# A change to a kernel

A Trainium2 kernel in raw Bass. Each change is traced through the code before it is run; then its result is given, and at the end why.

## The inputs

From the reference program:

~~~python
D_MODEL = 2048
BATCH = 1
SEQ = 512
DEPTH = 2
DEC_BATCH = 8
DEC_SEQ = 4
PAST_LEN = 512
PAGE_SIZE = 128
F32 = jnp.float32
GROUP_W = D_MODEL // 4
RET_HEADS = 4
RET_DV = GROUP_W // RET_HEADS
RET_DK = RET_DV // 2
RET_CHUNK = 128
SB_HEADS = 4
SB_HD = GROUP_W // SB_HEADS
SB_BLOCK = 128
DSA_HEADS = 4
DSA_HD = GROUP_W // DSA_HEADS
IDX_HEADS = 8
IDX_HD = 64
DSA_TOPK_MAX = 256
DSA_BLOCK = 128
DSA_CACHE_W = 2 * DSA_HD + IDX_HD
RW_HD = 64
RW_HEADS = GROUP_W // RW_HD
RW_DECAY_LORA = 96
RW_A_LORA = 96
SHIFT_W = 3 * GROUP_W + RW_DECAY_LORA + RW_A_LORA
RW_LN_EPS = 64e-5
NORM_EPS = 1e-6
ROPE_BASE = 10000.0
IN_COLS = sum(n for _, n in COL_SIZES)
kernel_name = 'hybrid_ret_sb_dsa_rwkv7_step'
_drawn_inputs = setup_inputs
def setup_inputs(seed: int = 0) -> dict:
    key = jax.random.key(seed)
    ks = jax.random.split(key, 24)
    n_pages = PAST_LEN // PAGE_SIZE
    n_used = DEC_BATCH * n_pages
    n_pool = n_used + max(1, n_used // 4)
    nrm = lambda k, s, sc: sc * jax.random.normal(k, s, F32)
    x_prompt = nrm(ks[0], (BATCH, SEQ, D_MODEL), 1.0)
    x_sample = nrm(ks[1], (DEC_BATCH, DEC_SEQ, D_MODEL), 1.0)
    cache_sb_kv = nrm(ks[2], (DEPTH, n_pool, PAGE_SIZE, 2, SB_HEADS, SB_HD), 1.0)
    cache_dsa = nrm(ks[3], (DEPTH, n_pool, PAGE_SIZE, DSA_CACHE_W), 1.0)
    state_ret = nrm(ks[4], (DEPTH, DEC_BATCH, RET_HEADS, RET_DK, RET_DV), 0.5)
    state_wkv = nrm(ks[5], (DEPTH, DEC_BATCH, RW_HEADS, RW_HD, RW_HD), 0.3)
    state_shift = nrm(ks[6], (DEPTH, DEC_BATCH, SHIFT_W), 1.0)
    page_table = jax.random.permutation(ks[7], n_pool)[:n_used].reshape(DEC_BATCH, n_pages).astype(jnp.int32)
    norm_g = 1.0 + nrm(ks[8], (DEPTH, D_MODEL), 0.02)
    w_in = nrm(ks[9], (DEPTH, D_MODEL, IN_COLS), D_MODEL ** -0.5)
    shift_mu = jax.random.uniform(ks[10], (DEPTH, SHIFT_W), F32)
    rw_w0 = jax.random.uniform(ks[11], (DEPTH, GROUP_W), F32, -3.0, 0.0)
    rw_w2 = nrm(ks[12], (DEPTH, RW_DECAY_LORA, GROUP_W), 0.5 * RW_DECAY_LORA ** -0.5)
    rw_a0 = nrm(ks[13], (DEPTH, GROUP_W), 0.1)
    rw_a2 = nrm(ks[14], (DEPTH, RW_A_LORA, GROUP_W), 0.5 * RW_A_LORA ** -0.5)
    rw_kk = 0.85 + nrm(ks[15], (DEPTH, GROUP_W), 0.05)
    rw_ka = 1.0 + nrm(ks[16], (DEPTH, GROUP_W), 0.05)
    rw_rk = nrm(ks[17], (DEPTH, RW_HEADS, RW_HD), 0.1)
    rw_lnx_w = 1.0 + nrm(ks[18], (DEPTH, GROUP_W), 0.02)
    rw_lnx_b = nrm(ks[19], (DEPTH, GROUP_W), 0.01)
    w_out = nrm(ks[20], (DEPTH, D_MODEL, D_MODEL), D_MODEL ** -0.5)
    final_g = 1.0 + nrm(ks[21], (D_MODEL,), 0.02)
    return {'x_prompt': x_prompt, 'x_sample': x_sample, 'cache_sb_kv': cache_sb_kv, 'cache_dsa': cache_dsa,
            'state_ret': state_ret, 'state_wkv': state_wkv, 'state_shift': state_shift, 'page_table': page_table,
            'norm_g': norm_g, 'w_in': w_in, 'shift_mu': shift_mu, 'rw_w0': rw_w0, 'rw_w2': rw_w2,
            'rw_a0': rw_a0, 'rw_a2': rw_a2, 'rw_kk': rw_kk, 'rw_ka': rw_ka, 'rw_rk': rw_rk,
            'rw_lnx_w': rw_lnx_w, 'rw_lnx_b': rw_lnx_b, 'w_out': w_out, 'final_g': final_g}
def setup_inputs(seed=0):
    import zlib
    import numpy as np
    out = dict(_drawn_inputs(seed))
    spreads = {}
    factors = {'rw_kk': 3.144, 'rw_lnx_w': 6.727, 'rw_lnx_b': 24.228, 'final_g': 7.618}
    for name, (base, spread) in spreads.items():
        noise = np.random.default_rng([zlib.crc32(name.encode()), seed]).standard_normal(out[name].shape)
        drawn = base * np.exp(spread * noise) if base else spread * noise
        out[name] = jnp.asarray(drawn.astype(out[name].dtype))
    for name, factor in factors.items():
        out[name] = (out[name] * factor).astype(out[name].dtype)
    return out
~~~

## The kernel

This version passes the check below. Parts that the changes do not touch are left out, as marked.

~~~python
from contextlib import ExitStack, contextmanager
import numpy as np
import concourse.bass as bass
from concourse import mybir
F32 = mybir.dt.float32
F32R = mybir.dt.float32r
I32 = mybir.dt.int32
ALU = mybir.AluOpType
ACT = mybir.ActivationFunctionType
AX = mybir.AxisListType
P = 128
D = 2048
KT = D // P
# ... lines 14 to 18 left out
NT = NP + NS
# ... lines 20 to 49 left out
    at, parts = {}, []
# ... lines 51 to 54 left out
        at[name] = (sum(x.shape[1] for x in parts), a.shape[1])
# ... lines 56 to 65 left out
    same = t[:, None] // DS == t[None] // DS
# ... lines 67 to 102 left out
class Steps:
    def __init__(self, engine, sem):
        self.engine, self.sem, self.n = engine, sem, 0
# ... lines 106 to 109 left out
    def wait(self):
        self.engine.wait_ge(self.sem, self.n)
# ... lines 112 to 114 left out
class Loads:
    def __init__(self, engine, sem):
        self.engine, self.sem, self.n = engine, sem, 0
    def __call__(self, out, in_):
        self.n += 16
        self.engine.dma_start(out, in_).then_inc(self.sem, 16)
    def wait(self):
        self.engine.wait_ge(self.sem, self.n)
# ... lines 123 to 176 left out
def turn(nc, k, name, jobs):
    turned, kept_v, kept_s = k.signals[:3]
    R = 4
    with ExitStack() as ctx:
        _, ps = scope(nc, ctx)
        banks = ps(f"{name}_banks", [P, R, 512])
        with stage(nc, k.signals) as block:
# ... lines 184 to 195 left out
            def copies(engine, copy, kept, odd):
                for n, (_, outs) in enumerate(jobs):
                    if n % 2 != odd:
                        continue
                    engine.wait_ge(turned, n + 1)
                    for m, (view, dst) in enumerate(outs):
                        last = copy(dst, view(banks[:, n % R, :]))
                    last.then_inc(kept, 1)
            @block.vector
            def _(dve):
                copies(dve, dve.tensor_copy, kept_v, 0)
            @block.scalar
            def _(act):
                copies(act, act.copy, kept_s, 1)
HALF_K = KT // 2
HALF_N = NT // 2
def split_pair(sb, name):
    return sb(f"{name}_hi", [P, KT, NT], F32R), sb(f"{name}_lo", [P, KT, NT], F32R)
# ... lines 214 to 217 left out
def project(nc, k, l, name, weights, tiles, source, keep, gates=(), due=None):
    product_ready, kept_a, kept_v, rounded, parted, used, opened, stepped = k.signals[:8]
# ... lines 220 to 227 left out
    with ExitStack() as ctx:
        _, ps = scope(nc, ctx)
        psum = ps(f"{name}_psum", [P, 2, 2, 512])
        with stage(nc, k.signals) as block:
            @block.sync
            def _(sp):
                store = Loads(sp, stored)
                def store_tile(i):
                    sp.wait_ge(kept_v, i + 1)
                    store(x_rows(k)[:, i, :], k.xT[:, i, :])
                for u in range(pieces):
                    if keep is None and u % 2 == 0 and u >= 8:
                        store_tile(u // 2 - 4)
                    if keep is None and u % 8 == 3:
                        part = slice(u // 8 * KT // 4, (u // 8 + 1) * KT // 4)
                        sp.dma_start(k.xT[:, part, :], x_rows(k)[:, part, :]).then_inc(x_arrived[u // 8], 16)
                    col, width, twice = tiles[u // 2]
                    half = slice(HALF_K * (u % 2), HALF_K * (u % 2) + HALF_K)
                    if u >= 4:
                        sp.wait_ge(parted, u - 3)
# ... lines 248 to 262 left out
            def _(pe):
                for i in range(len(tiles)):
# ... lines 265 to 267 left out
                    for u in (2 * i, 2 * i + 1):
                        pe.wait_ge(parted, u + 1)
                        for t in range(HALF_K):
                            f = HALF_K * (u % 2) + t
                            first, last_k = f == 0, f == KT - 1
# ... lines 273 to 280 left out
                def _(pool):
                    for i in range(4):
                        mix = k.mixT[:, due[0] + i, :]
                        pool.tensor_tensor(mix, mix, k.ft[:, due[1] + i, :], ALU.mult).then_inc(gated, 1)
            def slots_free(engine, i):
                if due is not None and i == 0:
                    engine.wait_ge(gated, 4)
            def piece_free(engine, u):
                if u >= 3:
                    v = u - 3
                    engine.wait_ge(used if v % 2 == 0 else product_ready, v // 2 + 1)
            @block.scalar
            def _(act):
                def round_piece(u):
                    act.wait_ge(loaded[u % 4], arrived[u])
                    piece_free(act, u)
                    act.copy(k.w_hi[:, u % 3, :, :], k.raw[:, u % 4, :, :]).then_inc(rounded, 1)
                for u in range(3):
                    round_piece(u)
                for i in range(len(tiles)):
                    for u in (2 * i + 3, 2 * i + 4):
                        if u == 2 * i + 4:
                            act.wait_ge(product_ready, i + 1)
                            if keep is not None:
                                slots_free(act, i)
                                act.copy(keep[:, slots[i], 0:HALF_N], psum[:, i % 2, 0, 0:HALF_N]).then_inc(kept_a, 1)
# ... lines 307 to 315 left out
            def _(dve):
                step = Steps(dve, stepped)
                def part_piece(u):
                    dve.wait_ge(rounded, u + 1)
                    piece_free(dve, u)
                    dve.tensor_tensor(k.w_lo[:, u % 3, :, :], k.raw[:, u % 4, :, :], k.w_hi[:, u % 3, :, :], ALU.subtract).then_inc(parted, 1)
# ... lines 322 to 329 left out
                for i in range(len(tiles)):
                    for u in (2 * i + 3, 2 * i + 4):
                        if u == 2 * i + 4:
# ... lines 333 to 336 left out
                            else:
                                if i % (KT // 4) == 0:
                                    dve.wait_ge(x_arrived[i // (KT // 4)], 16)
                                for c, kept in ((0, kept_a), (1, kept_v)):
                                    x = k.xT[:, i, HALF_N * c:HALF_N * c + HALF_N]
                                    dve.tensor_tensor(x, x, psum[:, i % 2, c, 0:HALF_N], ALU.add).then_inc(kept, 1)
                        if u < pieces:
                            part_piece(u)
                        if u == 2 * i + 4 and 0 <= i - 1 < len(gates):
                            silu(i - 1)
def project_group(nc, k, l, name, tiles, gates, due):
    project(nc, k, l, name, k.w_in, [(*t, t == (4864, 64)) for t in tiles], k.h, k.ft, gates, due)
def project_out(nc, k, l):
    with ExitStack() as ctx:
        sb, _ = scope(nc, ctx)
        hi, lo = split_pair(sb, "mix")
        rounded, = k.signals[:1]
        with stage(nc, k.signals) as block:
            @block.scalar
            def _(act):
                for t in range(KT):
                    act.copy(hi[:, t, :], k.mixT[:, t, :]).then_inc(rounded, 1)
            def rest(engine, tiles):
                for t in tiles:
                    engine.wait_ge(rounded, t + 1)
                    engine.tensor_tensor(lo[:, t, :], k.mixT[:, t, :], hi[:, t, :], ALU.subtract)
            @block.vector
            def _(dve):
                rest(dve, [t for t in range(KT) if t % 3 != 1])
            @block.gpsimd
            def _(pool):
                rest(pool, range(1, KT, 3))
        weight_buffers(k, "out", sb)
        project(nc, k, l, "out", k.w_out, [(P * i, P, False) for i in range(KT)], (hi, lo), None)
def turn_x(nc, k, rows):
    jobs = []
    for a in range(TT):
        n = P if a < QB else NS
        for q in range(4):
            jobs.append(([rows[0:n, a, P * (4 * q + i):P * (4 * q + i + 1)] for i in range(4)],
                         [(lambda b, n=n: b[:, 0:4 * n].rearrange("p (i t) -> p i t", t=n), k.xT[:, 4 * q:4 * q + 4, a * P:a * P + n])]))
# ... lines 378 to 384 stand in the diff
        sq = sb(f"{name}_sq", [P, 2, NT])
        rs = sb(f"{name}_rs", [P, NT])
        sums = ps(f"{name}_sums", [P, 2, 512])
        pair = isinstance(out, tuple)
        with stage(nc, k.signals) as block:
            @block.sync
            def _(sp):
                for i in range(4):
                    part = slice(i * KT // 4, (i + 1) * KT // 4)
                    sp.dma_start(k.xT[:, part, :], x_rows(k)[:, part, :]).then_inc(arrived[i], 16)
            @block.scalar
            def _(act):
                for t in range(KT):
                    if t % (KT // 4) == 0:
                        act.wait_ge(arrived[t // (KT // 4)], 16)
                    if t >= 2:
                        act.wait_ge(summed, t - 1)
                    act.activation(sq[:, t % 2, :], k.xT[:, t, :], ACT.Square).then_inc(squared, 1)
                act.wait_ge(scaled, 2)
# ... lines 404 to 410 stand in the diff
                    pe.wait_ge(squared, t + 1)
                    pe.matmul(sums[:, 0, :], k.c("ones"), sq[:, t % 2, 0:NP], start=(t == 0), stop=(t == KT - 1))
# ... lines 413 to 438 stand in the diff
        rows = sb("prm_rows", [PRM_ROWS, P])
        loaded, cleared = k.signals[:2]
        with stage(nc, k.signals) as block:
            @block.vector
            def _(dve):
                dve.memset(rows[:, :], 0.0).then_inc(cleared, 1)
            @block.sync
            def _(sp):
                sp.wait_ge(cleared, 1)
                load = Loads(sp, loaded)
                def full(row, ap, n):
                    load(rows[row:row + n, :], ap[bass.ds(l, 1)].rearrange("a (n p) -> (a n) p", p=P))
                full(ROW_G, k.norm_g, KT)
                for row, ap in ((ROW_W0, k.rw_w0), (ROW_A0, k.rw_a0), (ROW_KK, k.rw_kk), (ROW_KA, k.rw_ka),
                                (ROW_LNW, k.rw_lnx_w), (ROW_LNB, k.rw_lnx_b)):
                    full(row, ap, 4)
                load(rows[ROW_RK:ROW_RK + 4, :], k.rw_rk[bass.ds(l, 1)].rearrange("a (j h) d -> (a j) (h d)", h=2))
                mu = k.shift_mu[bass.ds(l, 1)]
                for first, col, n in ((0, 0, 4), (5, 608, 8)):
                    load(rows[ROW_MU + first:ROW_MU + first + n, :], mu[:, col:col + P * n].rearrange("a (n p) -> (a n) p", p=P))
                for slot, col in ((4, 512), (13, 1632)):
                    load(rows[ROW_MU + slot:ROW_MU + slot + 1, 0:LORA], mu[:, col:col + LORA])
                load.wait()
        turn(nc, k, "prm", [([rows[:, :]], [(lambda b: b[:, 0:PRM_ROWS], k.prm[:, :])])])
def x_rows(k):
    return k.x_spill.rearrange("p (k t) -> p k t", t=NT)
def store_x(nc, k):
    stored, = k.signals[:1]
    with stage(nc, k.signals) as block:
        @block.sync
        def _(sp):
            store = Loads(sp, stored)
            store(x_rows(k), k.xT[:, :, :])
            store.wait()
def store_y(nc, k):
    with ExitStack() as ctx:
        sb, _ = scope(nc, ctx)
        rows = sb("fg_rows", [KT, P])
        fg = sb("fg", [P, KT])
        yT = sb("yT", [P, KT, NT])
# ... lines 479 to 482 left out
            def _(sp):
                sp.dma_start(rows[:, :], k.final_g.rearrange("(n p) -> n p", p=P)).then_inc(moved, 16)
                sp.wait_ge(moved, 16)
        turn(nc, k, "fgt", [([rows[:, :]], [(lambda b: b[:, 0:KT], fg[:, :])])])
# ... lines 487 to 495 left out
            def _(sp):
                store = Loads(sp, moved)
                store(k.y_prompt.rearrange("b (a p) d -> p (b a) d", p=P), y[:, 0:QB, :])
                store(k.y_sample.rearrange("b t d -> (b t) d"), y[0:NS, QB, :])
                store.wait()
# ... lines 501 to 503 left out
        def _(dve):
            for i in range(3):
                dve.tensor_tensor(k.mixT[:, first + i, :], k.mixT[:, first + i, :], k.ft[:, g + i, :], ALU.mult)
        @block.gpsimd
        def _(pool):
            pool.tensor_tensor(k.mixT[:, first + 3, :], k.mixT[:, first + 3, :], k.ft[:, g + 3, :], ALU.mult)
def tokens(a):
    return (P, slice(a * P, a * P + P)) if a < QB else (NS, slice(NP, NT))
def side_by_side(n, width):
    return lambda b: b[:, 0:width * n].rearrange("p (i t) -> p i t", t=n)
def retention(nc, k, l):
    ft = k.ft
    with ExitStack() as ctx:
        sb, ps = scope(nc, ctx)
        qk = sb("ret_qk", [P, TT, 512])
        v = sb("ret_v", [P, TT, 512])
        rot = sb("ret_rot", [P, TT, 512])
        tmp = sb("ret_tmp", [P, TT, 4, 32])
        state = sb("ret_state", [P, 2, 2 * P])
        state_s = sb("ret_state_s", [P, NB, 2, P])
        qdz = sb("ret_qdz", [P, 2, 2, NS])
        qT, qdT, kz = ft[:, 0:2, :], ft[:, 2:4, :], ft[:, 4:8, :]
        jobs = []
        for a in range(TT):
            n, cols = tokens(a)
            jobs.append(([ft[:, s, cols] for s in range(4)], [(lambda b, n=n: b[0:n, :], qk[0:n, a, :])]))
            jobs.append(([ft[:, s, cols] for s in range(4, 8)], [(lambda b, n=n: b[0:n, :], v[0:n, a, :])]))
        turn(nc, k, "ret_in", jobs)
        turned, loaded = k.signals[:2]
        with stage(nc, k.signals) as block:
            @block.sync
            def _(sp):
                load = Loads(sp, loaded)
                for s in range(NB):
                    for par in range(2):
# ... lines 539 to 549 stand in the diff
                    w = a1 - a0
                    for part, (cos, sin) in enumerate((("cos", "sin"), ("cosk", "sink"))):
                        def halves(t):
                            h = t[0:n, a0:a1, 256 * part:256 * part + 256].rearrange("p a (h u d) -> p a h u d", h=4, u=2)
                            return h[:, :, :, 0, :], h[:, :, :, 1, :]
                        def table(name):
                            return k.c(name).rearrange("p (a d) -> p a d", d=32)[0:n, a0:a1].unsqueeze(2).to_broadcast([n, w, 4, 32])
                        def each(op, out, a, b, y):
                            for i in range(w):
                                last = dve.tensor_tensor(out[:, i], a[:, i], b[:, i], y)
                            op(last)
                        (x1, x2), (y1, y2) = halves(qk), halves(rot)
                        z = tmp[0:n, a0:a1]
                        each(step, y1, x1, table(cos), ALU.mult)
                        each(step.then, z, x2, table(sin), ALU.mult)
                        each(step, y2, x1, table(sin), ALU.mult)
                        each(step.then, y1, y1, z, ALU.subtract)
                        each(step.then, z, x2, table(cos), ALU.mult)
                        each(step.then, y2, y2, z, ALU.add)
                        dec = k.c("kdec" if part else "qdec").rearrange("p (r h) -> p r h", r=2)
                        for h in range(4):
                            col = slice(256 * part + 64 * h, 256 * part + 64 * h + 64)
                            step(dve.tensor_scalar(qk[0:n, a0:a1, col], rot[0:n, a0:a1, col], dec[0:n, r0, h:h + 1], None, ALU.mult))
        jobs = []
        for a in range(TT):
            n, cols = tokens(a)
            outs = [(side_by_side(n, 4), ft[:, 0:4, cols])]
            if a == QB:
                outs += [(lambda b, r=r: b[64 * r:64 * r + 64, 2 * NS:4 * NS].rearrange("p (i t) -> p i t", t=NS),
                          qdz[64 * r:64 * r + 64, r, :, :]) for r in range(2)]
            jobs.append(([t[0:n, a, P * i:P * i + P] for t in (rot, qk) for i in range(2)], outs))
            jobs.append(([rot[0:n, a, 256 + P * i:384 + P * i] for i in range(2)],
                         [(lambda b, n=n, r=r: b[64 * r:64 * r + 64, 0:2 * n].rearrange("p (i t) -> p i t", t=n),
                           kz[64 * r:64 * r + 64, 2 * r:2 * r + 2, cols]) for r in range(2)]))
        turn(nc, k, "ret_qk_T", jobs)
        scored, masked, made, kept, grown, carried, stored = k.signals[:7]
        with ExitStack() as inner:
            sb2, ps2 = scope(nc, inner)
            att = sb2("ret_att", [P, 2, 512])
            p_att, p_out, p_state = (ps2(f"ret_p_{x}", [P, 2, 512]) for x in ("att", "out", "state"))
            with stage(nc, k.signals) as block:
                @block.tensor
                def _(pe):
                    for c in range(QB):
# ... lines 594 to 598 left out
                        for h in range(4):
                            last = pe.matmul(p_att[:, c % 2, P * h:P * h + P], kz[:, 2 * (h % 2) + h // 2, tok],
# ... lines 601 to 609 left out
                        for h in range(4):
                            out = p_out[:, c % 2, P * h:P * h + P]
                            last = pe.matmul(out, v[:, c, P * h:P * h + P], att[:, c % 2, P * h:P * h + P], start=True, stop=(c == 0))
                            if c:
                                last = pe.matmul(out, state[:, h // 2, P * (h % 2):P * (h % 2) + P], qdT[:, h // 2, tok], start=False, stop=True)
                        last.then_inc(made, 1)
                @block.scalar
                def _(act):
                    for c in range(QB):
                        act.wait_ge(made, c + 1)
                        act.copy(k.mixT[:, 0:4, c * P:c * P + P], p_out[:, c % 2, :].rearrange("p (h t) -> p h t", h=4)).then_inc(kept, 1)
                @block.vector
                def _(dve):
                    for c in range(QB):
# ... lines 624 to 629 left out
                        for h in range(4):
                            r, j = h % 2, h // 2
                            s = state[64 * r:64 * r + 64, j, P * r:P * r + P]
# ... lines 633 to 636 left out
                def _(sp):
                    store = Loads(sp, stored)
                    sp.wait_ge(carried, QB)
                    for h in range(4):
                        r, j = h % 2, h // 2
                        store(k.p_ret[bass.ds(l, 1), 0, h].rearrange("a d e -> (a d) e"), state[64 * r:64 * r + 64, j, P * r:P * r + P])
                    store.wait()
        scored, masked, made, grown, spread, advanced, copied, stored = k.signals[:8]
        with ExitStack() as inner:
# ... lines 646 to 651 left out
            with stage(nc, k.signals) as block:
                @block.tensor
                def _(pe):
                    for h in range(4):
                        last = pe.matmul(p_att[:, NS * h:NS * h + NS], kz[:, 2 * (h % 2) + h // 2, NP:NT], qT[:, h // 2, NP:NT], start=True, stop=True)
                    last.then_inc(scored, 1)
                    pe.wait_ge(masked, 1)
                    for h in range(4):
                        pe.matmul(p_out[:, NS * h:NS * h + NS], v[0:NS, QB, P * h:P * h + P], att[:, h, :], start=True, stop=False, skip_group_check=True)
                        for s in range(NB):
                            last = pe.matmul(p_out[:, NS * h + DS * s:NS * h + DS * s + DS], state_s[:, s, h // 2, :],
                                             qdz[:, h % 2, h // 2, DS * s:DS * s + DS], start=False, stop=(s == NB - 1), skip_group_check=True)
# ... lines 664 to 673 left out
                def _(act):
                    act.wait_ge(made, 1)
                    act.copy(k.mixT[:, 0:4, NP:NT], p_out[:, 0:4 * NS].rearrange("p (h t) -> p h t", h=4)).then_inc(copied, 1)
# ... lines 677 to 698 left out
                def _(sp):
                    store = Loads(sp, stored)
                    sp.wait_ge(advanced, 4)
                    for h in range(4):
                        store(k.s_ret[bass.ds(l, 1), :, h].rearrange("a s d e -> (a d) s e"), state_s[64 * (h % 2):64 * (h % 2) + 64, :, h // 2, :])
                    store.wait()
        head_norm(nc, k, rot[:, :, :].rearrange("p a c -> p (a c)")[:, 0:4 * NT].rearrange("p (i t) -> p i t", t=NT))
def head_norm(nc, k, sq):
    squared, summed, scaled, powered, logged = k.signals[:5]
    with ExitStack() as ctx:
        _, ps = scope(nc, ctx)
        sums = ps("hn_sums", [P, 4, 512])
        sums_s = ps("hn_sums_s", [P, 4, NS])
        with stage(nc, k.signals) as block:
            @block.scalar
            def _(act):
                for i in range(4):
                    act.activation(sq[:, i, :], k.mixT[:, i, :], ACT.Square).then_inc(squared, 1)
                inverse_roots(act, scaled, logged, powered, sq)
            @block.tensor
            def _(pe):
                for i in range(4):
                    pe.wait_ge(squared, i + 1)
                    if i >= 1:
                        pe.wait_ge(scaled, 2 * i)
                    pe.matmul(sums[:, i, :], k.c("ones"), sq[:, i, 0:NP], start=True, stop=True)
                    pe.matmul(sums_s[:, i, :], k.c("ones"), sq[:, i, NP:NT], start=True, stop=True).then_inc(summed, 1)
            @block.vector
            def _(dve):
                for i in range(4):
                    dve.wait_ge(summed, i + 1)
                    dve.tensor_scalar(sq[:, i, 0:NP], sums[:, i, :], 1.0 / P, EPS, ALU.mult, ALU.add).then_inc(scaled, 1)
                    dve.tensor_scalar(sq[:, i, NP:NT], sums_s[:, i, :], 1.0 / P, EPS, ALU.mult, ALU.add).then_inc(scaled, 1)
                for i in range(4):
                    dve.wait_ge(powered, i + 1)
                    dve.tensor_tensor(k.mixT[:, i, :], k.mixT[:, i, :], sq[:, i, :], ALU.mult)
def stick_breaking(nc, k, l):
    ft = k.ft
    with ExitStack() as ctx:
# ... lines 738 to 750 left out
        with ExitStack() as inner:
# ... lines 752 to 757 left out
            with stage(nc, k.signals) as block:
                @block.sync
                def _(sp):
                    store = Loads(sp, stored)
                    for a in range(QB):
                        store(k.p_sb[bass.ds(l, 1), 0, a * P:a * P + P].rearrange("a t u h d -> (a t) (u h d)"), kv[:, a, :])
                    store(k.s_sb[bass.ds(l, 1)].rearrange("a n t u h d -> (a n t) (u h d)"), kv[0:NS, QB, :])
                    store.wait()
# ... lines 766 to 800 left out
                def _(act):
# ... lines 802 to 807 left out
                    for h in range(4):
# ... lines 809 to 818 left out
                        if h >= 1:
                            act.wait_ge(applied, h)
                            act.copy(k.mixT[:, 4 + h - 1, 0:NP], p_out[:, (h - 1) % 2, :]).then_inc(kept, 1)
                    act.wait_ge(applied, 4)
                    act.copy(k.mixT[:, 7, 0:NP], p_out[:, 1, :]).then_inc(kept, 1)
                @block.gpsimd
                def _(pool):
                    for h in range(4):
                        pool.wait_ge(exped, QB * (h + 1))
                        for b in range(QB):
                            w = blk(logs, h, b, 0, P)
                            last = pool.tensor_tensor(w, w, k.c("before"), ALU.mult)
                        last.then_inc(own, 1)
                @block.vector
                def _(dve):
# ... lines 834 to 843 left out
                    for h in range(4):
                        for b in range(QB):
                            x, g = blk(logs, h, b), blk(miss, h, b)
                            dve.wait_ge(opened, QB * h + b + 1)
                            steps.then(dve.scalar_tensor_tensor(x, g, 0.0, x, ALU.min, ALU.subtract))
                            steps.then(dve.tensor_tensor(g, x, g, ALU.subtract))
                            dve.tensor_tensor(g[:, 0:P], g[:, 0:P], k.c("before"), ALU.mult).then_inc(logged, 1)
# ... lines 851 to 858 left out
def stick_samples(nc, k, l, kv):
# ... lines 860 to 862 left out
    with ExitStack() as ctx:
# ... lines 864 to 874 left out
        def load_pages(engine, which, used, first, every):
            for u in range(first, NB * PAGES, every):
                if u >= RING:
                    used(u - RING)
                page = engine.value_load(k.pages[0:1, u:u + 1], min_val=0, max_val=POOL - 1)
                engine.dma_start(pages[:, u % RING, :], cache[bass.ds(l * POOL + page, 1), :, which].rearrange("a t x -> (a t) x")).then_inc(loaded[u % RING], 16)
        with ExitStack() as first:
# ... lines 882 to 885 left out
            with stage(nc, k.signals) as block:
                @block.sync
                def _(sp):
                    load_pages(sp, 0, lambda u: sp.wait_ge(turned, u + 1), 0, 1)
                @block.gpsimd
                def _(pool):
                    pool.memset(qs, 0.0).then_inc(zeroed, 1)
# ... lines 893 to 917 left out
                def copies(engine, copy, copied, odd, written):
                    for u in range(odd, NB * PAGES, 2):
                        engine.wait_ge(turned, u + 1)
                        s, p = divmod(u, PAGES)
                        if s >= 2:
                            engine.wait_ge(scored, s - 1)
                        copy(keys[:, s % 2, :, P * p:P * p + P], p_keys[:, u % 2, :].rearrange("p (h t) -> p h t", h=4)).then_inc(copied, 1)
                    engine.wait_ge(scored, NB)
                    copy(rows[:, 2 * odd:2 * odd + 2, :], p_rows[:, 2 * odd:2 * odd + 2, :]).then_inc(written, 1)
                @block.vector
                def _(dve):
                    dve.wait_ge(zeroed, 1)
                    for s in range(NB):
                        last = dve.tensor_copy(qs[:, s, :, DS * s:DS * s + DS], ft[:, 0:4, NP + DS * s:NP + DS * s + DS])
                    last.then_inc(spread, 1)
                    copies(dve, dve.tensor_copy, copied_v, 0, rows_v)
                @block.scalar
                def _(act):
                    copies(act, act.copy, copied_s, 1, rows_s)
# ... lines 937 to 941 left out
        both = (paged, new)
        with stage(nc, k.signals) as block:
            @block.vector
            def _(dve):
# ... lines 946 to 949 left out
                for i, part in enumerate(both):
                    dve.wait_ge(shrunk, 2 * i + 2)
                    step.then(dve.scalar_tensor_tensor(part(logs), part(low), 0.0, part(mag), ALU.min, ALU.subtract))
                    last = dve.tensor_tensor(part(miss), part(logs), part(low), ALU.subtract)
# ... lines 954 to 967 left out
            def _(act):
                for i, part in enumerate(both):
                    act.wait_ge(scaled, i + 1)
                    act.activation(part(mag), part(mag), ACT.Exp, scale=-1.0).then_inc(shrunk, 1)
                    act.wait_ge(shrunk, 2 * i + 1)
                    act.activation(part(mag), part(mag), ACT.Ln, bias=1.0).then_inc(shrunk, 1)
                for i, part in enumerate(both):
                    act.wait_ge(weighted, i + 1)
                    act.activation(part(logs), part(logs), ACT.Exp).then_inc(shrunk, 1)
# ... lines 977 to 993 left out
            def _(sp):
                load_pages(sp, 1, lambda u: sp.wait_ge(applied, u + 1), 0, 2)
            @block.scalar
            def _(act):
                load_pages(act, 1, lambda u: act.wait_ge(applied, u + 1), 1, 2)
# ... lines 999 to 1057 left out
            def _(sp):
                store = Loads(sp, stored)
                store(k.p_dsa[bass.ds(l, 1), 0].rearrange("a (n p) w -> p (a n) w", p=P), tm[:, 0:QB, 0:DSA_W])
                store(k.s_dsa[bass.ds(l, 1)].rearrange("a n t w -> (a n t) w"), tm[0:NS, QB, 0:DSA_W])
                store.wait()
            @block.gpsimd
            def _(pool):
                pool.memset(ikz[64:128, 0, :], 0.0)
                pool.memset(ikz[0:64, 1, :], 0.0)
            @block.vector
            def _(dve):
                for r in range(2):
                    dve.tensor_copy(ikz[64 * r:64 * r + 64, r, :], ft[64 * r:64 * r + 64, 6, 0:NP])
                dve.tensor_scalar(tm[:, 0:QB, 320:328], tm[:, 0:QB, 320:328], 8 ** -0.5, None, ALU.mult)
                dve.tensor_scalar(tm[0:NS, QB, 320:328], tm[0:NS, QB, 320:328], 8 ** -0.5, None, ALU.mult)
# ... lines 1073 to 1100 left out
def sparse_prompt(nc, k, tm, ikz, arranged):
    ft = k.ft
    with ExitStack() as ctx:
# ... lines 1104 to 1118 left out
        with stage(nc, k.signals) as block:
            @block.sync
            def _(sp):
                arranged.turn_weights(sp, k, tm, stored, loaded)
            @block.gpsimd
            def _(pool):
                arranged.arrange(pool, k, Steps(pool, pool_stepped), loaded)
# ... lines 1126 to 1162 left out
            def _(act):
# ... lines 1164 to 1170 left out
                def attend(q, h):
# ... lines 1172 to 1176 left out
                    if h >= 1:
# ... lines 1178 to 1181 left out
                        act.copy(probT[:, v % 2, 0:w], p_T[:, v % 2, 0:w]).then_inc(copied, 1)
                        act.wait_ge(applied, v + 1)
                        act.copy(k.mixT[:, 8 + h - 1, P * q:P * q + P], p_out[:, v % 2, 0:P]).then_inc(kept, 1)
# ... lines 1185 to 1237 left out
def sparse_samples(nc, k, l, tm, arranged):
# ... lines 1239 to 1241 left out
    with ExitStack() as ctx:
        sb, ps = scope(nc, ctx)
        iq, qs, wx = arranged.iq, arranged.qs, arranged.wx
        with ExitStack() as inner:
# ... lines 1246 to 1248 left out
            with ExitStack() as first:
# ... lines 1250 to 1256 left out
                with stage(nc, k.signals) as block:
                    @block.sync
                    def _(sp):
                        loads = [Loads(sp, loaded0), Loads(sp, loaded1)]
                        for s in range(NB):
                            if s >= 2:
                                sp.wait_ge(turned, s - 1)
                            for p in range(PAGES):
                                page = sp.value_load(k.pages[0:1, PAGES * s + p:PAGES * s + p + 1], min_val=0, max_val=POOL - 1)
                                loads[s % 2](pages[:, s % 2, p, 0:DSA_W], cache[bass.ds(l * POOL + page, 1)].rearrange("a t w -> (a t) w"))
                    @block.gpsimd
                    def _(pool):
                        for s in range(NB):
                            pool.wait_ge((loaded0, loaded1)[s % 2], 16 * PAGES * (s // 2 + 1))
                            pool.tensor_copy(pages[:, s % 2, :, DSA_W:DSA_W + 64], pages[:, s % 2, :, 256:DSA_W]).then_inc(doubled, 1)
# ... lines 1272 to 1308 left out
                    def _(act):
                        for s in range(NB):
# ... lines 1311 to 1313 left out
                            act.copy(ikeys[:, s % 2, :], p_ikeys[:, :]).then_inc(copied_s, 1)
# ... lines 1315 to 1331 left out
            with stage(nc, k.signals) as block:
                @block.sync
                def _(sp):
                    load = Loads(sp, loaded)
                    for u in range(NB * PAGES):
                        page = sp.value_load(k.pages[0:1, u:u + 1], min_val=0, max_val=POOL - 1)
                        load(vals[:, u // PAGES, u % PAGES, :], cache[bass.ds(l * POOL + page, 1)].rearrange("a t w -> (a t) w")[:, P:2 * P])
# ... lines 1339 to 1357 left out
                def _(act):
                    act.wait_ge(biased, 1)
                    act.activation(logit[:, :], logit[:, :], ACT.Exp, bias=small[:, 0:1], accum_out=small[:, 1:2]).then_inc(exped, 1)
                    act.wait_ge(applied, 1)
                    act.copy(k.mixT[:, 8:12, NP:NT], p_out[:, 0:P].rearrange("p (h t) -> p h t", h=4))
# ... lines 1363 to 1383 left out
        sb, _ = scope(nc, ctx)
# ... lines 1385 to 1395 left out
def token_shift(nc, k, l):
    ft = k.ft
    with ExitStack() as ctx:
        sb, _ = scope(nc, ctx)
# ... lines 1400 to 1407 left out
            def _(sp):
                sp.dma_start(rows[:, :], k.state_shift[bass.ds(l, 1)].rearrange("a n w -> (a n) w")).then_inc(loaded, 16)
                sp.wait_ge(loaded, 16)
# ... lines 1411 to 1415 left out
        at = 0
# ... lines 1417 to 1422 left out
        with stage(nc, k.signals) as block:
            @block.sync
            def _(sp):
                store = Loads(sp, loaded)
                store(k.p_shift[bass.ds(l, 1)].rearrange("a n w -> (a n) w"), last_p[:, :])
                store(k.s_shift[bass.ds(l, 1)].rearrange("a n w -> (a n) w"), last_s[:, :])
                store.wait()
            @block.vector
            def _(dve):
                step = Steps(dve, stepped)
                for slot, n, w, col in SHIFT_RUNS:
                    x, d = ft[0:w, slot:slot + n, :], diff[0:w, 0:n, :]
                    seqs = lambda t, i: t[:, i, NP:NT].rearrange("p (s t) -> p s t", t=DS)
                    dve.tensor_tensor(d[:, :, 1:NP], x[:, :, 0:NP - 1], x[:, :, 1:NP], ALU.subtract)
                    dve.tensor_scalar(d[:, :, 0:1], x[:, :, 0:1], -1.0, None, ALU.mult)
                    for i in range(n):
                        dve.tensor_tensor(seqs(d, i)[:, :, 1:DS], seqs(x, i)[:, :, 0:DS - 1], seqs(x, i)[:, :, 1:DS], ALU.subtract)
                        last = dve.tensor_tensor(seqs(d, i)[:, :, 0], first[0:w, slot + i, :], seqs(x, i)[:, :, 0], ALU.subtract)
# ... lines 1441 to 1444 left out
def rwkv_vectors(nc, k, l, outer):
    ft = k.ft
    sb, _ = scope(nc, outer)
# ... lines 1448 to 1452 left out
    with ExitStack() as ctx:
# ... lines 1454 to 1460 left out
            def _(sp):
                load = Loads(sp, loaded)
                load(lora[:, 0, :], k.rw_w2[bass.ds(l, 1)].rearrange("a r c -> (a r) c"))
                load(lora[:, 1, :], k.rw_a2[bass.ds(l, 1)].rearrange("a r c -> (a r) c"))
# ... lines 1465 to 1541 left out
            def _(act):
                inverse_roots(act, bounded, logged, inverted, norms, scale=KK_SCALE)
# ... lines 1544 to 1546 left out
        with stage(nc, k.signals) as block:
            @block.vector
            def _(dve):
                for i in range(5):
                    if i < 4:
# ... lines 1552 to 1556 left out
                        dve.tensor_tensor(tmp[:, i % 2, 0:NP], lam[:, i % 2, :], w, ALU.subtract).then_inc(shifted, 1)
# ... lines 1558 to 1581 left out
        sb, _ = scope(nc, ctx)
# ... lines 1583 to 1587 left out
            def _(sp):
                sp.dma_start(k.sample_rows, rows[:, :, :].rearrange("p v c -> p (v c)")).then_inc(k.signals[0], 16)
                sp.wait_ge(k.signals[0], 16)
class Samples:
    def __init__(self, nc, k, l, sb):
        self.k, self.l = k, l
        self.vec = sb("rs_vec", [P, DS, 6, C])
        self.state = k.mixT[:, 12:16, :].rearrange("p k t -> p (k t)")[:, 0:HALF * C].rearrange("p (i j) -> p i j", j=C)
# ... lines 1596 to 1600 left out
    def load(self, load, halves):
        k = self.k
        if 0 in halves:
            load(self.state, k.state_wkv[bass.ds(self.l, 1)].rearrange("a s h (b i) j -> (a s h b) i j", b=2))
# ... lines 1605 to 1612 left out
    def advance(self, pool, step, reduced, t):
        S, Z = self.state, self.tmp[:, :, :]
# ... lines 1615 to 1624 left out
    def store_states(self, store):
        store(self.k.s_wkv[bass.ds(self.l, 1)].rearrange("a s h (b i) j -> (a s h b) i j", b=2), self.state)
# ... lines 1627 to 1633 left out
def rwkv_chunks(nc, k, l):
    ft = k.ft
    with ExitStack() as ctx:
        sb, ps = scope(nc, ctx)
        state = sb("rc_state", [P, 2, 4, P])
# ... lines 1639 to 1651 left out
        _, ps = scope(nc, banks)
# ... lines 1653 to 1658 left out
        with stage(nc, k.signals) as block:
            @block.sync
            def _(sp):
                samples.load(Loads(sp, loaded), (0,))
            @block.scalar
            def _(act):
                samples.load(Loads(act, loaded_too), (1,))
            @block.vector
            def _(dve):
                dve.memset(state[:], 0.0)
                for t in zeroed[0::2]:
                    dve.memset(t, 0.0)
                dve.wait_ge(loaded, 16 * (1 + NB))
                dve.wait_ge(loaded_too, 16 * NB)
                samples.choose(dve, Steps(dve, chosen))
            @block.gpsimd
            def _(pool):
                for t in zeroed[1::2]:
                    pool.memset(t, 0.0)
        made, by_v, by_s, by_p = (k.signals[2 * i:2 * i + 2] for i in range(4))
        advanced, advanced_v, advanced_s, stepped, reduced = k.signals[8:13]
        def spread(copy, dst, src):
            for rows in (LOW, UP):
                last = copy(dst[rows, :, rows], src[rows])
            return last
        for c in range(0, NC, 2):
            with stage(nc, k.signals) as block:
                @block.tensor
                def _(pe):
# ... lines 1688 to 1710 left out
                    def x_products(q):
                        summed(bank[q][1], P, ((mats["kappa"][:, q], full(state[:, q])), (mats["k_kappa"][:, q], full(mats["v_rows"][:, q]))))
# ... lines 1713 to 1768 left out
                    for q in range(2):
# ... lines 1770 to 1778 left out
                        summed(bank[q][0], C, ((state[:, q], lambda j: k.kr[:, j, c + q, 1, :]), (u_mat, lambda j: beta_r[:, q, j, :]),
                                               (mats["v_rows"][:, q], lambda j: k_r[:, q, j, :])))
                @block.gpsimd
                def _(pool):
                    done = [Steps(pool, s) for s in by_p]
                    for q in range(2):
                        done[q](spread(pool.tensor_copy, mats["kappa"][:, q], k.kr[:, :, c + q, 0, :]))
                    for q in range(2):
                        done[q].wait()
                    samples.advance(pool, Steps(pool, stepped), reduced, c // 2)
                @block.scalar
                def _(act):
                    done = [Steps(act, s) for s in by_s]
                    moved = Steps(act, advanced_s)
                    def keep(q, after, name, n):
                        act.wait_ge(made[q], after)
                        done[q](act.copy(mats[name][:, q], pairs(bank[q][n])))
                    for q in range(2):
                        done[q](spread(act.copy, mats["k"][:, q], k.bk[:, :, c + q, 1, :]))
                    for q in range(2):
                        done[q](spread(act.copy, mats["v"][:, q], ft[:, V_SLOT:V_SLOT + 4, C * (c + q):C * (c + q + 1)]))
# ... lines 1800 to 1815 left out
                    moved(act.copy(x_mat[:], pairs(bank[0][1])))
                    for q in range(2):
                        keep(q, 20, "inv", 0)
                    for q in range(2):
                        if q == 1:
                            act.wait_ge(advanced, 5)
                            moved(act.copy(x_mat[:], pairs(bank[1][1])))
                        act.wait_ge(advanced, 4 * q + 4)
                        moved(act.copy(ft[:, R_SLOT:R_SLOT + 4, C * (c + q):C * (c + q + 1)], bank[q][0][:, 0:4 * C].rearrange("p (j t) -> p j t", j=4)))
                @block.vector
                def _(dve):
# ... lines 1827 to 1873 left out
                    for q in range(2):
# ... lines 1875 to 1880 left out
                        new = state[:, 1 - q]
                        moved.then(dve.tensor_tensor(new, state[:, q], pairs(bank[q][3]), ALU.add))
# ... lines 1883 to 1886 left out
        turn(nc, k, "rc_state", [([state[:, 0, j, :] for j in range(4)], [(lambda b: b[:, :].rearrange("p (j f) -> p j f", j=4), outT[:, :, :])])])
        with stage(nc, k.signals) as block:
            @block.scalar
            def _(act):
                store = Loads(act, k.signals[0])
                samples.store_states(store)
                for h in range(H8):
                    r = h % 2
                    store(k.p_wkv[bass.ds(l, 1), 0, h].rearrange("a i j -> (a i) j"), outT[C * r:C * r + C, h // 2, C * r:C * r + C])
                store.wait()
            @block.sync
            def _(sp):
                samples.store(Loads(sp, k.signals[1]), Loads(sp, k.signals[2]), row)
        turn(nc, k, "rsy", [([row[:, P * i:P * i + P] for i in range(4)], [(side_by_side(NS, 4), ft[:, R_SLOT:R_SLOT + 4, NP:NT])])])
def rwkv_out(nc, k):
    ft = k.ft
    with ExitStack() as ctx:
        sb, ps = scope(nc, ctx)
        sq = sb("ro_sq", [P, 4, NT])
# ... lines 1906 to 1908 left out
        with stage(nc, k.signals) as block:
            @block.tensor
            def _(pe):
# ... lines 1912 to 1918 left out
                for i in range(4):
# ... lines 1920 to 1922 left out
                    sum_up(sq[:, i, :], i, 1)
            @block.scalar
            def _(act):
                for i in range(4):
                    act.wait_ge(centered, i + 1)
                    act.activation(sq[:, i, :], ft[:, R_SLOT + i, :], ACT.Square).then_inc(squared, 1)
                inverse_roots(act, scaled, logged, powered, sq)
            @block.vector
            def _(dve):
# ... lines 1932 to 1940 left out
                for i in range(4):
                    dve.wait_ge(summed, 4 + i + 1)
                    for cols, total in both(i, 1):
                        dve.tensor_scalar(sq[:, i, cols], total, 1.0 / C, LN_EPS, ALU.mult, ALU.add).then_inc(scaled, 1)
                for i in range(4):
                    y, out = ft[:, R_SLOT + i, :], k.mixT[:, 12 + i, :]
                    dve.wait_ge(powered, i + 1)
                    step.then(dve.scalar_tensor_tensor(y, y, k.prm[:, ROW_LNW + i:ROW_LNW + i + 1], sq[:, i, :], ALU.mult, ALU.mult))
# ... lines 1949 to 1957 left out
def build(nc, tensors, groups="ABCD", probe=None):
    k = Core(tensors)
    with ExitStack() as ctx, nc.allow_non_contiguous_dma(reason="rows of a few values"):
        sb, _ = scope(nc, ctx)
        k.signals = [ctx.enter_context(nc.semaphore(f"signal_{i}")) for i in range(24)]
# ... lines 1963 to 1967 left out
        k.mixT = sb("mixT", [P, KT, NT])
        k.x_spill = nc.dram_tensor("x_spill", (P, KT * NT), F32, kind="Internal").ap()
# ... lines 1970 to 1973 left out
        with ExitStack() as own:
            sb2, _ = scope(nc, own)
            rows = sb2("x_in_rows", [P, TT, D])
            k.xT = sb2("xT_in", [P, KT, NT])
            with stage(nc, k.signals) as block:
                @block.sync
                def _(sp):
                    load = Loads(sp, arrived)
                    load(k.table[:, :], k.consts)
                    load(k.pages[:, :], k.page_table.rearrange("a b -> (a b)").unsqueeze(0))
                    load.wait()
                @block.scalar
                def _(act):
                    load = Loads(act, arrived_x)
                    load(rows[:, 0:QB, :], k.x_prompt.rearrange("b (a p) d -> p (b a) d", p=P))
                    load(rows[0:NS, QB, :], k.x_sample.rearrange("b t d -> (b t) d"))
                    load.wait()
                @block.vector
                def _(dve):
                    dve.memset(k.mixT[:, :, :], 0.0)
            turn_x(nc, k, rows)
            store_x(nc, k)
        with nc.Fori(0, DEPTH) as l:
            with ExitStack() as layer:
                sb2, _ = scope(nc, layer)
                k.ft = sb2("ft", [P, SLOTS, NT])
                with ExitStack() as most:
                    sb3, _ = scope(nc, most)
                    k.h = split_pair(sb3, "h")
                    with ExitStack() as own:
                        k.xT = scope(nc, own)[0]("xT_norm", [P, KT, NT])
                        load_parameters(nc, k, l)
                        norm(nc, k, "norm", k.prm[:, ROW_G:ROW_G + KT], k.h)
# ... lines 2007 to 2024 left out
                        def _(sp):
                            sp.dma_start(probe[bass.ds(l, 1)].rearrange("a p n -> (a p) n"), k.mixT[:, :, :].rearrange("p k t -> p (k t)")).then_inc(moved, 16)
                            sp.wait_ge(moved, 16)
            with ExitStack() as own:
                k.xT = scope(nc, own)[0]("xT_out", [P, KT, NT])
                project_out(nc, k, l)
        with ExitStack() as own:
            k.xT = scope(nc, own)[0]("xT_last", [P, KT, NT])
# ... lines 2033 to 2048 left out
~~~

## The check

Each version is built for the chip and then run in the instruction-level simulator with its race detector on. The run must end, and the outputs must be finite and agree with the reference within bounds. A version can fail by a data race, a semaphore race, a deadlock, NaN or inf, wrong values, a read of memory that it has not written, or a refusal by the build. The simulator fills memory that was never written with NaN and refuses most reads of bytes that still belong to an earlier tile. The race detector takes semaphore waits and drains, with what follows from them, as order. Queue order serves between TensorE's matmuls and transposes, except in the row-tile case below; on another engine it does not order a compute instruction's write after an earlier compute instruction's read, whatever the distance. It also counts as data races, when nothing orders them, two engines on one PSUM bank and 32-partition quadrant, reads included; two matmuls from different row tiles of one tiling mode into one bank and quadrant; and two Pool instructions in which different Q7 cores both read or both write the same 16 partitions, the cores being counted from each operand's start partition. A wait on an engine's compute instruction covers its earlier compute instructions. Most reads of SBUF or PSUM bytes last written under another tensor's name are refused, padding included.

## Change 1, to the kernel above

~~~diff
--- before.py
+++ after.py
@@ -378,7 +378,6 @@
     turn(nc, k, "xin", jobs)
 def norm(nc, k, name, gains, out):
     squared, summed, scaled, powered, logged, normed, rounded = k.signals[:7]
-    parted = k.signals[12:14]
     arrived = k.signals[8:12]
     with ExitStack() as ctx:
         sb, ps = scope(nc, ctx)
@@ -404,7 +403,7 @@
                 inverse_root(act, logged, rs[:, :]).then_inc(powered, 1)
                 for t in range(KT if pair else 0):
                     act.wait_ge(normed, t + 1)
-                    act.copy(out[0][:, t, :], sq[:, t % 2, :]).then_inc(rounded, 1)
+                    act.copy(out[0][:, t, :], k.xT[:, t, :]).then_inc(rounded, 1)
             @block.tensor
             def _(pe):
                 for t in range(KT):
@@ -413,26 +412,25 @@
                     pe.matmul(sums[:, 1, 0:NS], k.c("ones"), sq[:, t % 2, NP:NT], start=(t == 0), stop=(t == KT - 1)).then_inc(summed, 1)
             def rest(engine, t):
                 engine.wait_ge(rounded, t + 1)
-                engine.tensor_tensor(out[1][:, t, :], sq[:, t % 2, :], out[0][:, t, :], ALU.subtract).then_inc(parted[t % 2], 1)
+                engine.tensor_tensor(out[1][:, t, :], k.xT[:, t, :], out[0][:, t, :], ALU.subtract)
             if pair:
                 @block.gpsimd
                 def _(pool):
-                    for t in range(1, KT, 2):
-                        rest(pool, t)
+                    for t in range(KT):
+                        if t % 3:
+                            rest(pool, t)
             @block.vector
             def _(dve):
                 dve.wait_ge(summed, KT)
                 dve.tensor_scalar(rs[:, 0:NP], sums[:, 0, :], 1.0 / D, EPS, ALU.mult, ALU.add).then_inc(scaled, 1)
                 dve.tensor_scalar(rs[:, NP:NT], sums[:, 1, 0:NS], 1.0 / D, EPS, ALU.mult, ALU.add).then_inc(scaled, 1)
                 dve.wait_ge(powered, 1)
-                for t in range(KT + 1):
+                for t in range(KT + 2):
                     if t < KT:
-                        if pair and t >= 2:
-                            dve.wait_ge(parted[t % 2], t // 2)
-                        y = sq[:, t % 2, :] if pair else out[:, t, :]
+                        y = k.xT[:, t, :] if pair else out[:, t, :]
                         dve.scalar_tensor_tensor(y, k.xT[:, t, :], gains[:, t:t + 1], rs[:, :], ALU.mult, ALU.mult).then_inc(normed, 1)
-                    if pair and t % 2 == 1:
-                        rest(dve, t - 1)
+                    if pair and t >= 2 and (t - 2) % 3 == 0:
+                        rest(dve, t - 2)
 def load_parameters(nc, k, l):
     with ExitStack() as ctx:
         sb, _ = scope(nc, ctx)
@@ -539,11 +537,13 @@
                         load(state_s[64 * par:64 * par + 64, s, :, :],
                              k.state_ret[bass.ds(l, 1), s].rearrange("a (j b) d e -> a b d j e", b=2)[0, par])
                 load.wait()
+            @block.gpsimd
+            def _(pool):
+                pool.memset(state[:, :, :], 0.0)
+                pool.memset(qdz[:, :, :, :], 0.0)
             @block.vector
             def _(dve):
                 step = Steps(dve, turned)
-                dve.memset(state[:, :, :], 0.0)
-                dve.memset(qdz[:, :, :, :], 0.0)
                 dve.memset(kz[64:128, 0:2, :], 0.0)
                 dve.memset(kz[0:64, 2:4, :], 0.0)
                 for r0, (n, a0, a1) in enumerate(((P, 0, QB), (NS, QB, TT))):
~~~

### Trace

1. The hunks, in order.
   - `norm` loses `parted = k.signals[12:14]`.
   - ACT's rounding copy now reads `k.xT[:, t, :]` instead of `sq[:, t % 2, :]`.
   - `rest` subtracts from `k.xT[:, t, :]` and loses its increment of `parted[t % 2]`.
   - Pool takes the tiles with `t % 3 != 0` instead of the odd ones.
   - The DVE loop runs to `KT + 2`, drops its wait on `parted`, writes `y = k.xT[:, t, :]` in the pair case, and calls `rest(dve, t - 2)` when `(t - 2) % 3 == 0`.
   - In `retention`, the memsets of `state` and `qdz` move from DVE to a new Pool block in the same stage.

2. Coverage of `out[1]`, with KT = 2048 / 128 = 16. Pool takes t = 1, 2, 4, 5, 7, 8, 10, 11, 13, 14. DVE calls `rest` at loop values 2, 5, 8, 11, 14, 17, which are tiles 0, 3, 6, 9, 12, 15. `range(KT + 2)` ends at 17, so tile 15 is included. Ten plus six is sixteen, each tile once.

3. Can the chain deadlock? DVE trips 0, 1 and 2 issue the scale for tiles 0, 1, 2 and bring `normed` to 3. Trip 2 then waits in `rest(dve, 0)` for `rounded >= 1`. ACT needs only `normed >= 1` for its copy of tile 0. In a middle trip, 8, nine scales have been issued and `rest(dve, 6)` needs `rounded >= 7`, for which ACT needs `normed >= 7`. In trip 17 no scale is issued, since `t < KT` is false, and `rest(dve, 15)` needs `rounded >= 16`, for which ACT needs `normed >= 16`, reached at trip 15. ACT never waits on Pool or on a subtraction, so there is no cycle.

4. Does the in-place write of `k.xT[:, t, :]` race with ACT's Square reads? ACT's last Square increments `squared` to 16, PE waits for `squared >= t + 1` before each matmul pair, and the second matmul increments `summed`. DVE starts with `dve.wait_ge(summed, KT)`. All sixteen Square reads are therefore complete before the first scale. Closed by that wait.

5. Does DVE write over, or read, `xT` ahead of the load? The DMAs on `arrived[0..3]` each add 16. ACT waits for 16 on each at t = 0, 4, 8, 12, before the Squares that lead to `summed = 16`. The loads' writes are thus ordered before DVE's access through ACT and PE.

6. The instruction itself reads `k.xT[:, t, :]` as its first tensor and writes exactly the same bytes. The Trainium skill warns about a single-source operation whose output partially overlaps its input in the two-port modes. Here the overlap is exact, and there are two tensor inputs, xT and rs, so each output element depends only on its own input element. No shift exists for a port to run into.

7. Read after write on the tile. ACT's copy waits `normed >= t + 1`, attached to the scale of tile t. Pool and DVE wait `rounded >= t + 1`, attached to ACT's copy, which followed the scale. Both the scaled xT and `out[0]` are therefore complete before the subtraction, for DVE's own earlier write too. The Trainium skill says that DVE queue order alone does not make such a read safe; the semaphore path through ACT supplies what is needed.

8. What did the removed `parted` waits protect? They kept `sq[:, t % 2, :]` from being rewritten two tiles later while a subtraction still read it. Now each tile has its own bytes `k.xT[:, t, :]`, written once after the Squares. Scale 2 writes tile 2, not tile 0, so no write after read remains. `sq` has no writer after the Squares in the pair case. No printed line in `norm` still names `parted`.

9. Is the un-normalised x needed afterwards? The `norm` in the layer loop works on `xT_norm`, a scope that is closed before `project_out`. The residual in `project_out` uses `xT_out`, filled by `sp.dma_start(k.xT[:, part, :], x_rows(k)[:, part, :])` from `x_spill`. `norm` only reads `x_spill`. Group projections pass `keep = k.ft`, so the branch that adds into `k.xT` is not taken. Overwriting `xT_norm` loses nothing.

10. The non-pair call, with `out` a single tensor: `y = out[:, t, :]` as before, the ACT loop has zero trips, no Pool block exists, and trips 16 and 17 issue nothing.

11. Operands: Pool reads SBUF only (`xT`, `out[0]`) and writes `out[1]` in SBUF, which is legal. All operands start at partition 0, so each Q7 core keeps its own 16 partitions. For DVE both subtraction inputs start in quadrant 0, so the hang described for mixed quadrants has no case.

12. Are the last subtractions complete when `norm` ends, without any increment? The body of `stage` is left out. The printed `project_out` has its `rest` with no increment before the consumer stage reads `lo`, on both DVE and Pool, so the closing of a stage must order unsignalled engine work for that version to be race-free. The same boundary covers these tiles, which have the same engines and kind of instruction.

13. `retention` memsets. `state` and `qdz` are separate SBUF tensors. In this stage SP writes `state_s`, and the printed DVE lines touch `kz`, `qk`, `rot` and `tmp`. No other printed access in the stage names `state` or `qdz`. `qdz` has its next writes in `turn(nc, k, "ret_qk_T", jobs)`, a later stage, and `state` is used in stages after that. The boundary from step 12 orders them.

14. Did the DVE memsets feed a count? They had no `then_inc`, and `step = Steps(dve, turned)` counts only its own steps. The kz memsets stay on DVE ahead of the rotation. `kz` lies in `ft[:, 4:8, :]`, read by the preceding `turn`, in an earlier stage. The Pool memsets start at partition 0 over 128 partitions in different tensors, and they write zeros everywhere, so the halves of `qdz` not filled by the turn remain zero.

15. Space is unchanged, as no allocation is altered. The rounding values are the same: hi from the scaled fp32 tile, lo from the difference, only held at another address.

16. Weighing: no step left a fault. The riskiest new access is DVE's in-place write of `k.xT[:, t, :]` over bytes that ACT squared earlier. It is closed by `dve.wait_ge(summed, KT)`, while the reload from `x_spill` closes the question of lost data. The remaining doubt is the unprinted `stage`. The forecast is a pass.

Verdict before the run: it passes the check (chance of passing: 95 in 100).

### Result

The version passed the check.

## Why change 1 passed

A near version failed with a data race:

~~~text
RaceCondition: Serialization hazard (Pool instruction with Q7 core 4 writing SBUF partitions 64-79 then Pool instruction with Q7 core 0 writing SBUF partitions 64-79): the earlier instruction is Pool instruction #17 and engine Pool is only synchronized with Pool instructions through #15 when the current instruction issues; two Q7 cores both reading, or both writing, the same 16 SBUF partitions at the same time can corrupt data and hang the Pool engine (seen on trn2 hardware). Make the Pool engine wait for the earlier instruction's completion before it issues the current one.
Earlier instruction:
I-2404 :  PL Memset out=[dt.float32@ret_qdz_set:[[128, 128], [1, 128]]] mode=Const constant=0 
[cut]
~~~

From that version to this one:

~~~diff
--- before.py
+++ after.py
@@ -542,9 +542,9 @@
                 pool.memset(state[:, :, :], 0.0)
                 pool.memset(qdz[:, :, :, :], 0.0)
-                pool.memset(kz[64:128, 0:2, :], 0.0)
-                pool.memset(kz[0:64, 2:4, :], 0.0)
             @block.vector
             def _(dve):
                 step = Steps(dve, turned)
+                dve.memset(kz[64:128, 0:2, :], 0.0)
+                dve.memset(kz[0:64, 2:4, :], 0.0)
                 for r0, (n, a0, a1) in enumerate(((P, 0, QB), (NS, QB, TT))):
                     w = a1 - a0
~~~

The easiest place to break is the new Pool block in `retention`. `pool.memset(state[:, :, :], 0.0)` and `pool.memset(qdz[:, :, :, :], 0.0)` both start at partition 0, so each Q7 core writes the same 16 partitions in both, and no wait is needed between them.

The two zero fills that start elsewhere or cover half the partitions stay on DVE: `dve.memset(kz[64:128, 0:2, :], 0.0)` and `dve.memset(kz[0:64, 2:4, :], 0.0)`. The near version had them on Pool, right after the `qdz` memset. The message names Pool instruction #17, the memset of `ret_qdz` over 128 partitions, in which core 4 writes partitions 64-79, and then an instruction in which core 0 writes them. The later one is cut from the message. It is likely the memset of `kz[64:128, 0:2, :]`, since a start at 64 gives those partitions to core 0. Pool was synchronized only through #15.

The deciding rule comes from the check's text and the message: two Pool instructions in which different cores both write the same 16 partitions need a completion wait or an explicit drain between them, even where the tensors differ.

On a chip. No chip run of this version is shown, and a pass in the simulator leaves that open.

The trace in hindsight. The forecast was right. Step 14 came nearest: it noted that "The Pool memsets start at partition 0 over 128 partitions" and that the kz memsets stay on DVE. It did not draw the rule from that, namely that a memset starting at 64 beside them on Pool would give partitions 64-79 to core 0 after core 4. Step 11 did count the cores, but for other Pool instructions. Steps 12 and 13 rested on the left-out body of `stage`; step 12 inferred its ordering from `project_out`. The pass settles for the simulator that the boundary orders this work.

To carry over. When memsets or other work move to Pool, compare the start partitions of neighbouring Pool instructions as well as their tensors: different starts can give the same 16 partitions to different Q7 cores, and where both instructions read or both write them, that needs a completion wait or an explicit drain.
